# A change to a kernel

A Trainium2 kernel in Tile. Each change is traced through the code before it is run; then its result is given, and at the end why.

## The inputs

From the reference program:

~~~python
D_MODEL = 1024
BATCH = 1
SEQ = 256
DEPTH = 1
MEM_LEN = 256
SSM_WIDTH = 512
SSM_GROUP = 16
SSM_GROUPS = SSM_WIDTH // SSM_GROUP
SSM_STATE = 64
DSA_HEADS = 8
DSA_HEAD_DIM = 64
IDX_HEADS = 4
IDX_DIM = 64
IDX_TOPK_MAX = 256
Q_BLOCK = 128
MEM_HEADS = 4
MEM_HEAD_DIM = 128
N_BRANCHES = 3
ROPE_THETA = 10000.0
N_GROUPS = 4
EXPERTS_PER_GROUP = 8
N_EXPERTS = N_GROUPS * EXPERTS_PER_GROUP
TOP_K_EXPERTS = 2
EXPERT_FF = 512
EPS = 1e-6
IN_SPLITS = (SSM_WIDTH, DSA_HEADS * DSA_HEAD_DIM, DSA_HEAD_DIM, DSA_HEAD_DIM, IDX_HEADS * IDX_DIM, IDX_DIM, IDX_HEADS, MEM_HEADS * MEM_HEAD_DIM, N_BRANCHES * D_MODEL)
IN_COLS = sum(IN_SPLITS)
kernel_name = 'hybrid_s5_dsa_memxattn_hmoe'
F32 = jnp.float32
~~~

The reference program's inputs, by name, type and shape:

~~~text
x: float32 [1, 256, 1024]
mem: float32 [1, 256, 1024]
positions: int32 [1, 256]
g_mix: float32 [1, 1024]
g_mem: float32 [1, 1024]
w_in: float32 [1, 1024, 5060]
lam_re: float32 [1, 32, 64]
lam_im: float32 [1, 32, 64]
log_dt: float32 [1, 32]
b_re: float32 [1, 32, 64, 16]
b_im: float32 [1, 32, 64, 16]
c_re: float32 [1, 32, 16, 64]
c_im: float32 [1, 32, 16, 64]
d_skip: float32 [1, 512]
w_glu: float32 [1, 512, 512]
g_q: float32 [1, 64]
g_k: float32 [1, 64]
g_qm: float32 [1, 128]
g_km: float32 [1, 128]
w_mem_kv: float32 [1, 1024, 1024]
w_up_ssm: float32 [1, 512, 1024]
w_up_dsa: float32 [1, 512, 1024]
w_up_mem: float32 [1, 512, 1024]
w_out: float32 [1, 1024, 1024]
g_ffn: float32 [1, 1024]
w_group: float32 [1, 1024, 4]
b_group: float32 [1, 4]
w_expert: float32 [1, 1024, 32]
b_expert: float32 [1, 4, 8]
w_gate: float32 [1, 32, 1024, 512]
w_up: float32 [1, 32, 1024, 512]
w_down: float32 [1, 32, 512, 1024]
~~~

## The kernel

This version passes the check below. Parts that the changes do not touch are left out, as marked.

~~~python
from contextlib import ExitStack
import numpy as np
import concourse.bass as bass
import concourse.tile as tile
from concourse import mybir
from concourse._compat import with_exitstack
F32 = mybir.dt.float32
F32R = mybir.dt.float32r
BF16 = mybir.dt.bfloat16
I32 = mybir.dt.int32
I16 = mybir.dt.int16
U16 = mybir.dt.uint16
AF = mybir.ActivationFunctionType
ALU = mybir.AluOpType
AX = mybir.AxisListType
PSUM = bass.MemoryType.PSUM
D = 1024
T = 256
EPS = 1e-6
NE = 32
FF = 512
CAP = 32
# ... lines 23 to 26 left out
CW2 = float((np.array([TWO_PI - CW1], np.float32).view(np.uint32) & np.uint32(0xFFFFF000)).view(np.float32)[0])
CW3 = TWO_PI - CW1 - CW2
NEG = -3.0e38
MARK = -3.4e38
# ... lines 31 to 36 stand in the diff
def _offsets(widths):
    off, o = {}, 0
    for k, w in widths.items():
# ... lines 40 to 51 stand in the diff
    dbg = dbg or {}
    V, G, S, PE, SP = nc.vector, nc.gpsimd, nc.scalar, nc.tensor, nc.sync
    def dump(name, ap):
        if name in dbg:
            SP.dma_start(dbg[name], ap)
    def dump_sum(name, hi, lo):
        if name in dbg:
            t = sl(23, 0, 1024, b=4, t=T)
            V.tensor_tensor(t, hi, lo, ALU.add)
            SP.dma_start(dbg[name], t)
    pool = ctx.enter_context(tc.tile_pool(name="pool", bufs=1))
    arena = pool.tile([128, len(FIXED), SLOT], F32, name="arena")
    cur = {}
    def new(s, dt=F32):
# ... lines 66 to 71 stand in the diff
        n = int(np.prod(shape))
        v = misc[:, used[0]:used[0] + n]
        used[0] += n
        assert used[0] <= MISC, used[0]
        return v if len(shape) == 1 else v.rearrange("p (a b) -> p a b", a=shape[0])
    def sl(s, off, n, /, **dims):
        v = (cur[s] if s in GEN else arena[:, FIXED.index(s)])[:, off:off + n]
        if dims:
            names = list(dims)
            v = v.rearrange("p (" + " ".join(names) + ") -> p " + " ".join(names), **{k: dims[k] for k in names[:-1]})
        return v
    def ec(k):
        return early[:, E_OFF[k][0]:E_OFF[k][1]]
    ident, iota, halfpi = ec("ident"), ec("iota"), ec("halfpi")
# ... lines 86 to 93 left out
    def at():
        return AT.tile([128, 512], F32, tag="at", name="at")
    x_tok = sl(0, 0, 2048, t=2, d=D)
    for s_ in (1, 2, 3, 4):
        new(s_, F32R)
    for s_ in (5, 6, 13, 18, 24):
        new(s_)
    hT = [sl(s, 0, 2048, k=8, t=T) for s in (1, 2)]
    mT = [sl(s, 0, 2048, k=8, t=T) for s in (3, 4)]
    xT_raw, mT_raw = sl(5, 0, 2048, k=8, t=T), sl(6, 0, 2048, k=8, t=T)
    RAW, SPL = (7, 8, 9), (10, 11, 12)
# ... lines 105 to 111 left out
    def pair_of(n):
        if n not in made:
            new(places[n], F32R)
            made[n] = [sl(places[n], 1024 * i, 1024, k=4, t=T) for i in range(2)]
        return made[n]
    toks = [sl(*at_, 1024, t=2, c=512) for at_ in ((0, 0), (0, 1024), (13, 1024))]
    qT, qiT = sl(14, 0, 1024, k=4, t=T), sl(14, 1024, 512, k=2, t=T)
    kbd = sl(14, 1536, 512)
    a_tok, kibd, sneg = sl(15, 0, 904, t=2, c=452), sl(15, 904, 512), sl(15, 1416, 512, t=2, s=T)
    kmT, qmT = sl(16, 0, 1024, k=4, t=T), sl(16, 1024, 1024, k=4, t=T)
    vm, uT = sl(17, 0, 1024, t=2, c=512), sl(17, 1024, 1024, k=4, t=T)
    lC, lAB = sl(18, 0, 1024).rearrange("p (g k h) -> p g k h", g=16, k=2), \
        sl(18, 1024, 1024).rearrange("p (q w s) -> p q w s", q=4, w=2)
    mem_tok = sl(22, 0, 2048, t=2, d=D)
    sms = [sl(22, 1024 * i, 1024, h=4, s=T) for i in range(2)]
# ... lines 127 to 134 stand in the diff
    def job(name, lhs, srcs, w, evac):
        j = dict(name=name, lhs=lhs, srcs=srcs, w=w, evac=evac, kts=4 * len(srcs), w2={}, ps=None, done=False)
        jobs.append(j)
        for i in range(2 * len(srcs)):
            if i % 2 == 0:
                halves_q.append((j, i // 2))
            quarters.append((j, i, len(halves_q) - 1))
        return j
    nload = [0]
    def load_half(n):
# ... lines 145 to 151 stand in the diff
            return
        j, i, hc = quarters[q]
        load_half(hc)
        w = j["w"]
        src = sl(RAW[hc % 3], 2 * w * (i % 2), 2 * w)
        new(SPL[q % 3], F32R)
# ... lines 158 to 164 stand in the diff
        j, i, _ = quarters[q]
        if j["ps"] is None:
            j["ps"] = [pj() for _ in range(2)]
# ... lines 168 to 176 stand in the diff
                PE.matmul(ps, lhsT=lh, rhs=lo[:, k], start=False, stop=False)
                PE.matmul(ps, lhsT=ll, rhs=hi[:, k], start=False, stop=kt == j["kts"] - 1)
        if 2 * i + 2 == j["kts"]:
# ... lines 180 to 182 left out
            j["done"] = True
    rx, rm, rxh = mi(2), mi(2), mi(2)
    def scaled(dst, r):
# ... lines 186 to 188 left out
    def gated(n, nh):
        def ev(tt, ps):
            S.activation(gate(n)[:, tt, 512 * nh:512 * nh + 512], ps, AF.Tanh, scale=rxh[:, tt:tt + 1])
        return ev
    def halves(ap):
        return [ap[:, 0:4, :], ap[:, 4:8, :]]
# ... lines 195 to 197 left out
    def merge(n, nh, first):
        def ev(tt, ps):
            gt = gate(n)[:, tt, 512 * nh:512 * nh + 512]
            m = mg[:, tt, 512 * nh:512 * nh + 512]
            if first:
                V.scalar_tensor_tensor(m, gt, 1.0, ps, ALU.add, ALU.mult)
            else:
                V.scalar_tensor_tensor(gt, gt, 1.0, ps, ALU.add, ALU.mult)
                (V if n == "s" else G).tensor_tensor(m, m, gt, ALU.add)
        return ev
    def glu_ev(tt, ps):
        S.activation(tg[:, tt, :], ps, AF.Tanh, scale=0.5)
    def out_ev(nh):
        def ev(tt, ps):
            xs = x_tok[:, tt, 512 * nh:512 * nh + 512]
            V.scalar_tensor_tensor(xs, ps, 0.5, xs, ALU.mult, ALU.add)
        return ev
    Ju = job("u", hT, halves(A["w_u"]), 512, scaled(toks[0], rx))
    Ja = job("a", hT, halves(A["w_a"]), 452, scaled(a_tok, rx))
    Jq = job("q", hT, halves(A["w_q"]), 512, scaled(toks[1], rx))
# ... lines 218 to 245 stand in the diff
    def sumsq(dst, src):
        for tt in range(2):
            S.activation(junk, src[:, tt, :], AF.Square, accum_out=dst[:, tt:tt + 1])
    def inv_sqrt(v, n):
# ... lines 250 to 258 stand in the diff
    def reduce_angle(a, k):
        V.tensor_scalar(k, a, 1.0 / TWO_PI, MAGIC, ALU.mult, ALU.add)
        V.tensor_scalar(k, k, MAGIC, None, ALU.subtract)
        for c in (CW1, CW2, CW3):
            V.scalar_tensor_tensor(a, k, -c, a, ALU.mult, ALU.add)
        V.tensor_scalar(a, a, PI_LO, -PI_LO, ALU.min, ALU.max)
    turn, rdec = mi(16), mi(16)
    def ssm_params():
        sc = [sl(23, 520 + 16 * i, 16) for i in range(12)]
        lre, lim = ec("lre"), ec("lim")
        dt, are, th, thk, sth, cth, ar, ai, nn, t1, cr, ci = sc
# ... lines 270 to 276 left out
        S.activation(cth, thk, AF.Sin, scale=-1.0, bias=halfpi)
# ... lines 278 to 296 left out
        t2 = sl(21, 1024, 256, g=16, h=16)
# ... lines 298 to 314 left out
    for n_, nm in enumerate("qki"):
        rope_t[nm] = [sl(23, 768 + 256 * n_ + 128 * i, 128, t=2, c=64) for i in range(2)]
    def positions():
        V.tensor_copy(pc_f, posc)
        def parts(src, n, o):
            r = src.bitcast(U16).rearrange("p (n two) -> p n two", two=2)
            s = src.bitcast(I16).rearrange("p (n two) -> p n two", two=2)
            lo, hi = sl(13, o, n), sl(13, o + n, n)
# ... lines 323 to 327 left out
        for tt in range(2):
# ... lines 329 to 336 left out
        for tt in range(2):
            V.tensor_scalar_mul(ang[:, tt, :], ec("inv"), pc_f[:, tt:tt + 1])
# ... lines 339 to 341 left out
        S.activation(cos_t, angk, AF.Sin, scale=-1.0, bias=halfpi)
# ... lines 343 to 367 left out
    def head_rms(src, nh, dh, sq, slot, gb=None):
# ... lines 369 to 376 left out
    def cols(tt):
        return slice(tt * 128, tt * 128 + 128)
    def transposed(src, n):
        ps = tp()
# ... lines 381 to 386 left out
    def tables(hb):
# ... lines 388 to 393 left out
        G.tensor_scalar(k, k, 1.0, -MAGIC, ALU.mult, ALU.add)
        G.tensor_tensor(m, m, k, ALU.subtract)
        S.activation(b["st"], m, AF.Sin, scale=6.283185)
        S.activation(b["ct"], m, AF.Abs)
        S.activation(b["ct"], b["ct"], AF.Sin, scale=-6.283185, bias=halfpi)
    def ssm():
        yield from ssm_params()
        tables(0)
# ... lines 402 to 409 stand in the diff
            blk, rp = hb // 2, hb % 2
            if rp == 0:
                ps = tp()
                for w in range(2):
# ... lines 414 to 422 stand in the diff
                    PE.matmul(ps[:, 256 * j:256 * j + 256], lhsT=lAB[:, 2 * rp + j, w, :], rhs=uT[:, blk, :],
                              start=True, stop=True)
            RE, IM = (p.rearrange("p (j t) -> p j t", j=2) for p in (RE, IM))
# ... lines 426 to 455 left out
                V.scalar_tensor_tensor(uT[:, blk, :], uT[:, blk, :], ec("dskip")[:, blk:blk + 1], yps[:, 0:T],
                                       ALU.mult, ALU.add)
# ... lines 458 to 460 left out
        hi, lo = pair_of("ysp")
# ... lines 462 to 465 left out
        for tt in range(2):
# ... lines 467 to 469 left out
            hi, lo = (v[:, :, cols(tt)] for v in pair_of("ys"))
# ... lines 471 to 474 left out
    mx, ssum = mi(16), mi(16)
# ... lines 476 to 485 left out
    def p_transposed(sm, PT):
        for kt in range(2):
            ps = tp()
            for j in range(4):
                PE.transpose(ps[:, 128 * j:128 * j + 128], sm[:, j, kt * 128:kt * 128 + 128], ident)
            S.copy(PT[:, kt], ps.rearrange("p (b t) -> p b t", b=4))
    def y_split(n, h, c, ps):
        hi, lo = (v[:, h, c] for v in pair_of("y" + n))
        S.copy(hi, ps)
# ... lines 495 to 504 stand in the diff
        for tt in range(2):
            c = cols(tt)
            qk = sl(22, 512 * tt, 512, h=8, d=64)
            tmp = sl(22, 1024, 512)
            rope(qk[:, 0:5, :], a_tok[:, tt, 128:448].rearrange("p (h d) -> p h d", h=5), rope_t["i"], tt, 5, tmp)
            G.tensor_copy(qk[:, 5, :], qk[:, 4, :])
# ... lines 511 to 524 left out
        for tt in range(2):
# ... lines 526 to 541 left out
        for tt in range(2):
# ... lines 543 to 550 left out
        dump("sneg", sneg)
        yield Jq
        for tt in range(2):
            src = toks[1][:, tt, :].rearrange("p (h d) -> p h d", h=8)
            head_rms(src, 8, 64, sl(22, 512 * tt, 512), tt)
            yield 1.5
            qr = sl(22, 512 * tt, 512, h=8, d=64)
# ... lines 558 to 565 stand in the diff
            for h4 in range(2):
                sm, PT = sms[h4], PTs[h4]
                m = mx[:, 8 + 4 * h4:12 + 4 * h4]
                for i in range(2):
                    ps = at()
                    PE.matmul(ps, lhsT=qT[:, 2 * h4 + i, cols(tt)], rhs=kbd, start=True, stop=True)
                    for o in range(2):
                        V.tensor_tensor_reduce(sm[:, 2 * i + o, :], ps[:, 256 * o:256 * o + 256], sneg[:, tt, :], 1.0,
# ... lines 574 to 580 left out
                for i in range(2):
                    for o in range(2):
                        for kt in range(2):
                            PE.matmul(ps[64 * o:64 * o + 64, i, :], lhsT=v_tok[:, kt, :], rhs=PT[:, kt, 2 * i + o, :],
                                      start=kt == 0, stop=kt == 1)
                y_split("d", slice(2 * h4, 2 * h4 + 2), cols(tt), ps)
                yield 0.4
        dump_sum("ydT", *pair_of("yd"))
        for J, tok, dst, g in ((Jkm, toks[0], kmT, "gkm"), (Jqm, toks[2], qmT, "gqm")):
            yield J
            for tt in range(2):
# ... lines 592 to 602 stand in the diff
                    PE.matmul(ps[:, 256 * i:256 * i + 256], lhsT=qmT[:, 2 * h2 + i, cols(tt)], rhs=kmT[:, 2 * h2 + i, :],
                              start=True, stop=True)
                pv = ps.rearrange("p (h s) -> p h s", h=2)
                V.tensor_reduce(m[:, 2 * h2:2 * h2 + 2], pv, AX.X, ALU.max)
                S.copy(sm[:, 2 * h2:2 * h2 + 2, :], pv)
# ... lines 608 to 623 stand in the diff
                new(s_, F32R)
                mgT.append(sl(s_, 0, 2048, k=8, t=T))
        for tt in range(2):
            ps = transposed(mg[:, tt, 512 * nh:512 * nh + 512], 4).rearrange("p (b t) -> p b t", b=4)
# ... lines 628 to 634 stand in the diff
            if not ready:
                return
            g = min(ready, key=lambda g: g[1])
            try:
                r = next(g[0])
            except StopIteration:
                gens.remove(g)
                continue
            if isinstance(r, dict):
                g[2] = r
            else:
                g[1] += r
                g[2] = None
                budget -= r
    def drain(gen_done):
        while any(g[0] is gen_done for g in gens):
            n = len(gens)
# ... lines 652 to 663 stand in the diff
        s = RING[n % len(RING)]
        new(s)
        chunk_at[n] = sl(s, 0, SLOT)
        return chunk_at[n]
    def feed(upto):
        while fed[0] < min(upto, len(allc)):
            c = allc[fed[0]]
# ... lines 671 to 680 stand in the diff
            g = next((g for g in gens if g[0] is gen), None)
            if g is None or (g[2] is not None and not g[2]["done"]):
                return
            try:
                r = next(gen)
            except StopIteration:
                gens.remove(g)
                return
            g[2] = r if isinstance(r, dict) else None
    x2T_ = []
    def x2_T(nh):
        if not x2T_:
            new(24)
            x2T_.append(sl(24, 0, 2048, k=8, t=T))
        x2T = x2T_[0]
# ... lines 696 to 812 stand in the diff
    PE.matmul(pps[:, 1, :], lhsT=lc("tri"), rhs=asg_f[:, 1, :], start=False, stop=True)
# ... lines 814 to 820 stand in the diff
    cmax, nro = mi(1)[0:1], mi(1)[0:1].bitcast(I32)
    V.tensor_reduce(cmax, cps, AX.X, ALU.max)
    V.tensor_scalar(cmax, cmax, 1.0 / CAP, -0.5 / CAP - 0.5, ALU.mult, ALU.add)
    V.tensor_scalar(cmax, cmax, MAGIC, None, ALU.add)
# ... lines 825 to 864 stand in the diff
                    PE.matmul(gu[32 * q:32 * q + 32, :], lhsT=xe[:, kt, 32 * j:32 * j + 32],
                              rhs=w[:, kt % 4, 256 * (q % 2):256 * (q % 2) + 256], start=kt == 0, stop=kt == 7,
# ... lines 867 to 919 stand in the diff
    def rows8(m):
        return np.ascontiguousarray(m.reshape(128, 8, -1))
    def tiles(m):
        return np.ascontiguousarray(m.reshape(-1, 128, m.shape[1]).transpose(1, 0, 2))
    def rep(v):
        return np.broadcast_to(v.reshape(1, -1), (128, v.size))
    def pairs(m):
        m = m.reshape(16, 2, *m.shape[1:])
        return np.moveaxis(m, 0, 2).reshape(128, 16, *m.shape[3:])
# ... lines 929 to 942 stand in the diff
    }
    cr, ci = (i[n][0].transpose(0, 2, 1) for n in ("c_re", "c_im"))
    bc = [pairs(m).reshape(128, -1) for m in (i["b_re"][0], i["b_im"][0], cr, ci)]
# ... lines 946 to 951 stand in the diff
        "w_qm": rows8(w[:, 1476:1988]),
        "w_g": np.stack([rows8(w[:, 1988 + 512 * j:1988 + 512 * j + 512]) for j in range(6)]),
        "w_km": rows8(i["w_mem_kv"][0][:, :512]), "w_vm": rows8(i["w_mem_kv"][0][:, 512:]),
        "w_glu": tiles(i["w_glu"][0]),
# ... lines 956 to 962 stand in the diff
def kernel(**inputs):
    import concourse.bacc as bacc
    from concourse.bass_utils import run_bass_kernel_spmd
    arrays = layout(**inputs)
    nc = bacc.Bacc("TRN2", target_bir_lowering=False, num_devices=1)
# ... lines 968 to 974 stand in the diff
~~~

## The check

Each version is built for the chip and then run in the instruction-level simulator with its race detector on. The run must end, and the outputs must be finite and agree with the reference within bounds. A version can fail by a data race, a semaphore race, a deadlock, NaN or inf, wrong values, a read of memory that it has not written, or a refusal by the build. The simulator fills memory that was never written with NaN and refuses most reads of bytes that still belong to an earlier tile. Tile gives a tile its slot at its first write; tiles of one tag take their slots in the order in which the code first writes them, while other ready work may be reordered; a deadlock over slots is found when the kernel is built.

## Change 1, to the kernel above

~~~diff
--- before.py
+++ after.py
@@ -31,6 +31,7 @@
 THR = -3.35e38
 MS = 128.0 ** -0.5
 SLOT = 2048
+PAR = dict(b=[3.4], pm=4, a0=0.0, s0=0.0, m0=5.0, warm=12)
 NSLOT = 25
 GEN = (1, 2, 3, 4, 5, 6, 10, 11, 12, 13, 18, 24)
 FIXED = [s for s in range(NSLOT) if s not in GEN]
@@ -40,12 +41,12 @@
         off[k] = (o, o + w)
         o += w
     return off, o
-_EARLY = dict(gmix=8, gmem=8, halfpi=1, mask4=4, dskip=4, lre=16, lim=16, ldt=16, inv=32, iota=256, ident=128, gq=64,
+_EARLY = dict(halfpi=1, mask4=4, dskip=4, lre=16, lim=16, ldt=16, inv=32, iota=256, ident=128, gq=64,
               gk=64, gqm=128, gkm=128)
-_LATE = dict(gffn=8, bias=36, wr=288, tri=128, ones=128)
+_LATE = dict(gffn=8, gff=8, bias=36, wr=288, tri=128, ones=128)
 E_OFF, E_END = _offsets(_EARLY)
 L_OFF, L_END = _offsets(_LATE)
-MISC = 7 * 256 - E_END
+MISC = 7 * 256 - E_END - 16
 @with_exitstack
 def hybrid_kernel(ctx: ExitStack, tc: tile.TileContext, A: dict, out: bass.AP, dbg=None):
     nc = tc.nc
@@ -66,6 +67,7 @@
         if s in GEN:
             cur[s] = pool.tile([128, SLOT], dt, tag=f"s{s}", name=f"s{s}")
     early = pool.tile([128, E_END], F32, name="early")
+    g8 = pool.tile([128, 2, 8], F32, name="g8")
     misc = pool.tile([128, MISC], F32, name="misc")
     used = [0]
     def mi(*shape):
@@ -127,8 +129,13 @@
     PTs = [sl(23, 1024 * i, 1024).rearrange("p (k h q) -> p k h q", k=2, h=4) for i in range(2)]
     caus, cneg = sl(24, 0, 512, t=2, s=T), sl(24, 512, 512, t=2, s=T)
     Zp = [sl(24, 1024 + 512 * i, 512).rearrange("p (g r h) -> p g r h", g=16, r=2) for i in range(2)]
-    SP.dma_start(early, A["early"])
+    SP.dma_start(g8, A["g8"])
     SP.dma_start(xT_raw[:, 0:4], A["xT"][:, 0:4])
+    warm = sl(24, 0, 512).bitcast(BF16)
+    G.memset(warm, 0.0)
+    wps = at()
+    for _ in range(PAR["warm"]):
+        PE.matmul(wps, lhsT=warm[:, 0:128], rhs=warm[:, 0:512], start=True, stop=True)
     jobs = []
     quarters = []
     halves_q = []
@@ -145,7 +152,11 @@
         while nload[0] <= n and nload[0] < len(halves_q):
             j, i = halves_q[nload[0]]
             dst = sl(RAW[nload[0] % 3], 0, 4 * j["w"], k=4, w=j["w"])
-            SP.dma_start(dst, j["srcs"][i])
+            if nload[0] == 0:
+                for k in range(0, 4, 2):
+                    SP.dma_start(dst[:, k:k + 2], j["srcs"][i][:, k:k + 2])
+            else:
+                SP.dma_start(dst, j["srcs"][i])
             nload[0] += 1
     def split(q):
         if q >= len(quarters):
@@ -158,7 +169,7 @@
         hi, lo = (sl(SPL[q % 3], 1024 * n, 2 * w) for n in range(2))
         j["w2"][i] = [v.rearrange("p (k w) -> p k w", k=2) for v in (hi, lo)]
         S.copy(hi, src)
-        (G if q % 4 == 3 else V).tensor_tensor(lo, src, hi, ALU.subtract)
+        (G if q % PAR['pm'] == PAR['pm'] - 1 else V).tensor_tensor(lo, src, hi, ALU.subtract)
         if i % 2 == 1:
             load_half(hc + 3)
     def product(q):
@@ -168,9 +179,10 @@
         w = j["w"]
         hi, lo = j["w2"][i]
         lhs = j["lhs"]() if callable(j["lhs"]) else j["lhs"]
-        for k in range(2):
-            kt = 2 * i + k
-            for tt in range(2):
+        last = 2 * i + 2 == j["kts"]
+        for k, tt in [(k, tt) for tt in range(2) for k in range(2)] if last else \
+                [(k, tt) for k in range(2) for tt in range(2)]:
+                kt = 2 * i + k
                 ps = j["ps"][tt][:, :w]
                 lh, ll = (lhs[n][:, kt, tt * 128:tt * 128 + 128] for n in range(2))
                 PE.matmul(ps, lhsT=lh, rhs=hi[:, k], start=kt == 0, stop=False)
@@ -218,28 +230,32 @@
     Jkm = job("km", mT, halves(A["w_km"]), 512, scaled(toks[0], rm))
     Jvm = job("vm", mT, halves(A["w_vm"]), 512, scaled(vm, rm))
     Jqm = job("qm", hT, halves(A["w_qm"]), 512, scaled(toks[2], rx))
-    for n, b in (("d", 1), ("m", 2), ("s", 0)):
-        for nh in range(2):
-            Jgate = job("g" + n, hT, halves(A["w_g"][2 * b + nh]), 512, gated(n, nh))
-    Jd = [job("d", lambda: pair_of("yd"), [A["w_upb"][1, nh]], 512, merge("d", nh, True)) for nh in range(2)]
+    def gates(n, b):
+        return [job("g" + n, hT, halves(A["w_g"][2 * b + nh]), 512, gated(n, nh)) for nh in range(2)]
+    def ups(n, b):
+        return [job(n, lambda: pair_of("y" + n), [A["w_upb"][b, nh]], 512, merge(n, nh, n == "d")) for nh in range(2)]
+    Jgd, Jgm = gates("d", 1), gates("m", 2)
+    Jd, Jm = ups("d", 1), ups("m", 2)
+    Jgs = gates("s", 0)
     Jglu = job("glu", lambda: pair_of("ysp"), [A["w_glu"]], 512, glu_ev)
-    Jm = [job("m", lambda: pair_of("ym"), [A["w_upb"][2, nh]], 512, merge("m", nh, False)) for nh in range(2)]
-    Js = [job("s", lambda: pair_of("ys"), [A["w_upb"][0, nh]], 512, merge("s", nh, False)) for nh in range(2)]
+    Js = ups("s", 0)
     Jo = [job("o", mgT, halves(A["w_o"][nh]), 512, out_ev(nh)) for nh in range(2)]
     load_half(0)
     SP.dma_start(xT_raw[:, 4:8], A["xT"][:, 4:8])
     load_half(1)
+    SP.dma_start(early, A["early"])
     SP.dma_start(x_tok, A["x"].rearrange("(t p) d -> p t d", p=128))
+    posr, posc = sl(23, 256, 256).bitcast(I32), sl(23, 512, 2).bitcast(I32)
+    SP.dma_start(sl(21, 0, 1024), A["ssm_bc"])
     load_half(2)
-    posr, posc = sl(23, 256, 256).bitcast(I32), sl(23, 512, 2).bitcast(I32)
     SP.dma_start(posr, A["pos_row"])
     SP.dma_start(posc, A["pos_col"])
     bre, bim, cre, cim = (sl(21, 256 * i, 256, g=16, h=16) for i in range(4))
-    SP.dma_start(sl(21, 0, 1024), A["ssm_bc"])
     SP.dma_start(mT_raw, A["memT"])
     SP.dma_start(mem_tok, A["mem"].rearrange("(t p) d -> p t d", p=128))
     def split_T(dst, raw, g):
         for k in range(8):
+            yield 0.4
             S.activation(dst[0][:, k], raw[:, k], AF.Copy, scale=g[:, k:k + 1])
             V.scalar_tensor_tensor(dst[1][:, k], raw[:, k], g[:, k:k + 1], dst[0][:, k], ALU.mult, ALU.subtract)
     junk = sl(23, 1536, 512).bitcast(BF16)
@@ -250,9 +266,9 @@
         V.tensor_scalar(v, v, 1.0 / n, EPS, ALU.mult, ALU.add)
         S.activation(v, v, AF.Sqrt)
         V.reciprocal(v, v)
-    split_T(hT, xT_raw, ec("gmix"))
-    split(0)
-    split(1)
+    for n_, _ in enumerate(split_T(hT, xT_raw, g8[:, 0])):
+        if n_ in (1, 3):
+            split(n_ // 2)
     sumsq(rx, x_tok)
     inv_sqrt(rx, D)
     V.tensor_scalar_mul(rxh, rx, 0.5)
@@ -402,8 +418,8 @@
         yield Ju
         for tt in range(2):
             ps = transposed(toks[0][:, tt, :], 4)
-            V.tensor_copy(uT[:, :, cols(tt)], ps.rearrange("p (b t) -> p b t", b=4))
-        yield 1.3
+            S.copy(uT[:, :, cols(tt)], ps.rearrange("p (b t) -> p b t", b=4))
+        yield 0.1
         yps = None
         for hb in range(8):
             b = hbuf[hb % 2]
@@ -414,9 +430,9 @@
                     PE.transpose(ps[:, 128 * w:128 * w + 128], Zp[w].rearrange("p g r h -> p (g r h)")[
                         :, 128 * blk:128 * blk + 128], ident)
                 for q in range(4):
-                    V.tensor_scalar_mul(lAB[:, q].rearrange("p w s -> p (w s)"), ps[:, 0:256],
-                                        ec("mask4")[:, q:q + 1])
-                yield 1.4
+                    S.activation(lAB[:, q].rearrange("p w s -> p (w s)"), ps[:, 0:256], AF.Copy,
+                                 scale=ec("mask4")[:, q:q + 1])
+                yield 0.1
             RE, IM = at(), at()
             for w, ps in ((0, RE), (1, IM)):
                 for j in range(2):
@@ -495,10 +511,6 @@
         V.tensor_tensor(lo, ps, hi, ALU.subtract)
     def attention():
         yield from positions()
-        split_T(mT, mT_raw, ec("gmem"))
-        sumsq(rm, mem_tok)
-        inv_sqrt(rm, D)
-        yield 3.0
         G.memset(kbd, 0.0)
         G.memset(kibd, 0.0)
         yield Ja
@@ -558,8 +570,8 @@
             rope(qr, src, rope_t["q"], tt, 8, sl(22, 1024 + 512 * tt, 512))
             yield 1.9
             ps = transposed(sl(22, 512 * tt, 512), 4)
-            V.tensor_copy(qT[:, :, cols(tt)], ps.rearrange("p (b t) -> p b t", b=4))
-            yield 0.6
+            S.copy(qT[:, :, cols(tt)], ps.rearrange("p (b t) -> p b t", b=4))
+            yield 0.1
         dump("qT", qT)
         v_tok = a_tok[:, :, 64:128]
         for tt in range(2):
@@ -592,11 +604,12 @@
                 head_rms(tok[:, tt, :].rearrange("p (h d) -> p h d", h=4), 4, 128, sl(22, 512 * tt, 512), tt, ec(g))
                 yield 1.4
                 ps = transposed(tok[:, tt, :], 4)
-                V.tensor_copy(dst[:, :, cols(tt)], ps.rearrange("p (b t) -> p b t", b=4))
-                yield 0.6
+                S.copy(dst[:, :, cols(tt)], ps.rearrange("p (b t) -> p b t", b=4))
+                yield 0.1
         yield Jvm
-        for tt in range(2):
-            sm, PT, m = sms[tt], PTs[tt], mx[:, 8 + 4 * tt:12 + 4 * tt]
+        PT = sl(23, 0, 2048).rearrange("p (k h q) -> p k h q", k=2, h=4)
+        for tt in range(2):
+            sm, m = sms[tt], mx[:, 8 + 4 * tt:12 + 4 * tt]
             for h2 in range(2):
                 ps = at()
                 for i in range(2):
@@ -608,16 +621,22 @@
                 yield 0.6
             softmax(sm, m, MS)
             yield 0.5
-            p_transposed(sm, PT)
+            p_transposed(sm, PT[:, :, :, cols(tt)])
             yield 0.1
-            ps = at().rearrange("p (h t) -> p h t", h=4)
-            for h in range(4):
+        for h2 in range(2):
+            ps = at().rearrange("p (h t) -> p h t", h=2)
+            for i in range(2):
+                h = 2 * h2 + i
                 for kt in range(2):
-                    PE.matmul(ps[:, h, :], lhsT=vm[:, kt, 128 * h:128 * h + 128], rhs=PT[:, kt, h, :], start=kt == 0,
+                    PE.matmul(ps[:, i, :], lhsT=vm[:, kt, 128 * h:128 * h + 128], rhs=PT[:, kt, h, :], start=kt == 0,
                               stop=kt == 1)
-            y_split("m", slice(0, 4), cols(tt), ps)
+            y_split("m", slice(2 * h2, 2 * h2 + 2), slice(0, T), ps)
             yield 0.6
         dump_sum("ymT", *pair_of("ym"))
+    def memory():
+        sumsq(rm, mem_tok)
+        inv_sqrt(rm, D)
+        yield from split_T(mT, mT_raw, g8[:, 1])
     def merged_T(nh):
         if not mgT:
             for s_ in (5, 6):
@@ -628,7 +647,7 @@
             o = [mgT[n][:, 4 * nh:4 * nh + 4, cols(tt)] for n in range(2)]
             S.copy(o[0], ps)
             V.tensor_tensor(o[1], ps, o[0], ALU.subtract)
-    gens = [[attention(), 0.0, None], [ssm(), 0.0, None]]
+    gens = [[attention(), PAR['a0'], None], [ssm(), PAR['s0'], None], [memory(), PAR['m0'], None]]
     def advance(budget):
         while budget > 0:
             ready = [g for g in gens if g[2] is None or g[2]["done"]]
@@ -652,12 +671,14 @@
             advance(0.1)
             if len(gens) == n and all(g[2] is not None and not g[2]["done"] for g in gens):
                 return
-    RING = (1, 2, 19, 20, 21, 15, 23, 13, 3, 4, 7, 8, 9, 10, 11, 12, 5, 6, 24)
-    def chunks(src):
+    RING = (15, 23, 13, 3, 1, 2, 19, 20, 21, 18, 4, 16, 7, 8, 9, 10, 11, 12, 5, 6, 24)
+    def chunks(src, by_columns=False):
         g, u = (src(n).rearrange("(p k) f -> p k f", k=8) for n in ("w_gate", "w_up"))
         d = src("w_down").rearrange("(h b p) d -> p h b d", h=2, b=2)
-        return [v[:, 4 * i:4 * i + 4, :] for i in range(2) for v in (g, u)] + [d[:, i] for i in range(2)]
-    allc = [c for e in range(NE) for c in chunks(lambda n: A[n][e])]
+        dc = src("w_down").rearrange("(f p) d -> p f d", p=128)
+        return [v[:, 4 * i:4 * i + 4, :] for i in range(2) for v in (g, u)] + \
+            ([dc[:, :, 512 * i:512 * i + 512] for i in range(2)] if by_columns else [d[:, i] for i in range(2)])
+    allc = [c for e in range(NE) for c in chunks(lambda n: A[n][e], e == NE - 1)]
     fed = [0]
     chunk_at = {}
     def place(n):
@@ -671,10 +692,9 @@
             SP.dma_start(place(fed[0]).rearrange("p (k w) -> p k w", k=c.shape[1]), c)
             fed[0] += 1
     late = sl(14, 0, L_END)
-    gfr = sl(14, 1024, 1024)
     def lc(k):
         return late[:, L_OFF[k][0]:L_OFF[k][1]]
-    att, stt = gens[0][0], gens[1][0]
+    att, stt, mmt = (g[0] for g in gens)
     x_back = [False]
     def finish(gen):
         while True:
@@ -696,117 +716,94 @@
         for tt in range(2):
             ps = transposed(x_tok[:, tt, 512 * nh:512 * nh + 512], 4).rearrange("p (b t) -> p b t", b=4)
             (S.copy if tt else V.tensor_copy)(x2T[:, 4 * nh:4 * nh + 4, cols(tt)], ps)
+    ssq4 = mi(4)
+    def x2_half(nh):
+        x2_T(nh)
+        for tt in range(2):
+            S.activation(sl(22, 0, 512), x_tok[:, tt, 512 * nh:512 * nh + 512], AF.Square,
+                         accum_out=ssq4[:, 2 * nh + tt:2 * nh + tt + 1])
+    def logits(nh):
+        for kt in range(4 * nh, 4 * nh + 4):
+            PE.matmul(lps, lhsT=wr[:, kt, :], rhs=x2T_[0][:, kt, :], start=kt == 0, stop=kt == 7)
     for q in range(len(quarters)):
         j, i, _ = quarters[q]
+        if j is Jkm and i == 0:
+            finish(mmt)
         if j is Jd[0] and i == 0:
             finish(att)
             SP.dma_start(x_tok, A["x"].rearrange("(t p) d -> p t d", p=128))
             SP.dma_start(late, A["late"])
-            SP.dma_start(gfr, A["g_row"])
-        if j is Jglu and i == 0:
-            finish(stt)
-        if j is Js[0] and i == 0:
+            wr = lc("wr").rearrange("p (k w) -> p k w", k=8)
+            G.tensor_tensor(wr, wr, lc("gffn").unsqueeze(2).to_broadcast([128, 8, 36]), ALU.mult)
+        if j is Jglu and i == 0 or j is Js[0] and i == 0:
             finish(stt)
         if j is Jo[0] and i == 2:
             merged_T(1)
+            feed(12)
         split(q + 2)
         product(q)
         if gens:
-            advance(2.4 if q % 4 == 1 else 1.3)
+            advance(PAR['b'][min(q // 8, len(PAR['b']) - 1)] - (0 if q % PAR['pm'] == PAR['pm'] - 1 else 1.13))
         if j is Js[1] and i == 0:
             merged_T(0)
-        if j is Jo[1] and i == 0:
-            x2_T(0)
-        if j is Jd[0] and i == 0:
-            feed(2)
-        if j is Jm[0] and i == 0:
-            feed(7)
-        if j is Js[0] and i == 0:
-            feed(9)
-        if j is Jo[0] and i == 0:
-            feed(10)
-    feed(18)
+        if j is Jo[1] and i == 1:
+            x2_half(0)
+        for jj, n in ((Jd[1], 1), (Jgs[0], 4), (Jglu, 9), (Js[0], 10), (Jo[0], 11)):
+            if j is jj and i == 0:
+                feed(n)
+    feed(20)
     dump("x2", x_tok)
-    rto = [0]
-    new(18)
+    rto = [600]
     def rt(*shape):
         n = 2 * int(np.prod(shape, initial=1))
-        v = sl(18, rto[0], n)
+        v = sl(14, rto[0], n)
         rto[0] += n
-        assert rto[0] <= 1024
+        assert rto[0] <= 1216
         if not shape:
             return v
         names = ["t", "a", "b"][:1 + len(shape)]
         return v.rearrange("p (" + " ".join(names) + ") -> p " + " ".join(names), t=2,
                            **({"a": shape[0]} if len(shape) > 1 else {}))
-    ssq = rt()
-    for tt in range(2):
-        S.activation(sl(17, 0, 1024), x_tok[:, tt, :], AF.Square, accum_out=ssq[:, tt:tt + 1])
-    inv_sqrt(ssq, D)
-    r2 = ssq
-    x2_T(1)
-    wr = lc("wr").rearrange("p (k w) -> p k w", k=8)
-    V.tensor_tensor(wr, wr, lc("gffn").unsqueeze(2).to_broadcast([128, 8, 36]), ALU.mult)
+    r2, lgp, lst, mk = rt(), rt(16), rt(8), rt(16)
+    elr, lst2, elp = rt(32), rt(8), rt(16)
+    for t in (lgp, lst, lst2, elp):
+        G.memset(t, -1.0e30)
     lps = pj()[0:36, 0:256]
-    for kt in range(8):
-        PE.matmul(lps, lhsT=wr[:, kt, :], rhs=x2T_[0][:, kt, :], start=kt == 0, stop=kt == 7)
-    lgT = sl(17, 1024, 256)[0:36]
+    logits(0)
+    x2_half(1)
+    V.tensor_tensor(r2, ssq4[:, 0:2], ssq4[:, 2:4], ALU.add)
+    inv_sqrt(r2, D)
+    logits(1)
+    feed(21)
+    lgT = sl(22, 1024, 256)[0:36]
     V.tensor_copy(lgT, lps)
-    lg = rt(36)
     tps = tp()[:, 0:72].rearrange("p (t w) -> p t w", t=2)
     for tt in range(2):
         PE.transpose(tps[:, tt, :], lgT[:, cols(tt)], ident[0:36, 0:36])
-        V.scalar_tensor_tensor(lg[:, tt, :], tps[:, tt, :], r2[:, tt:tt + 1], lc("bias"), ALU.mult, ALU.add)
-    dump("lg", lg)
-    h2 = sl(16, 0, 2048, t=2, d=D)
-    for tt in range(2):
-        V.scalar_tensor_tensor(h2[:, tt, :].rearrange("q (k p) -> q p k", k=8),
-                               x_tok[:, tt, :].rearrange("q (p k) -> q p k", k=8), r2[:, tt:tt + 1],
-                               gfr.rearrange("q (p k) -> q p k", k=8), ALU.mult, ALU.mult)
-    gl, el = lg[:, :, 0:4], lg[:, :, 4:36].rearrange("p t (g e) -> p t g e", g=4)
-    gm, ge, gsum, oh, idx = rt(), rt(4), rt(), rt(4), rt()
-    i4 = iota[:, 0:4].unsqueeze(1).to_broadcast([128, 2, 4])
+        V.scalar_tensor_tensor(lgp[:, tt, 0:4], tps[:, tt, 0:4], r2[:, tt:tt + 1], lc("bias")[:, 0:4], ALU.mult, ALU.add)
+        V.scalar_tensor_tensor(elr[:, tt], tps[:, tt, 4:36], r2[:, tt:tt + 1], lc("bias")[:, 4:36], ALU.mult, ALU.add)
     def b_(t, n):
         return t.unsqueeze(2).to_broadcast([128, 2, n])
-    V.tensor_reduce(gm, gl, AX.X, ALU.max)
-    V.tensor_tensor(ge, gl, b_(gm, 4), ALU.subtract)
-    S.activation(ge, ge, AF.Exp)
-    V.tensor_reduce(gsum, ge, AX.X, ALU.add)
-    V.reciprocal(gsum, gsum)
-    V.tensor_scalar(oh, ge, 1.0, -99.0, ALU.is_ge, ALU.mult)
-    V.tensor_tensor(oh, oh, i4, ALU.add)
-    V.tensor_reduce(idx, oh, AX.X, ALU.min)
-    V.tensor_scalar(idx, idx, 99.0, None, ALU.add)
-    V.tensor_tensor(oh, i4, b_(idx, 4), ALU.is_equal)
-    esel, etmp = rt(8), rt(4, 8)
-    V.tensor_tensor(etmp, el, oh.unsqueeze(3).to_broadcast([128, 2, 4, 8]), ALU.mult)
-    V.tensor_reduce(esel, etmp.rearrange("p t g e -> p t e g"), AX.X, ALU.add)
-    em, ex = rt(), rt(16)
-    V.tensor_reduce(em, esel, AX.X, ALU.max)
-    V.tensor_tensor(esel, esel, b_(em, 8), ALU.subtract)
-    G.memset(ex, -5.0)
-    S.activation(ex[:, :, 0:8], esel, AF.Exp)
-    top, pair, mk, esum = rt(8), rt(8), rt(16), rt()
-    G.memset(pair, -5.0)
+    gl, el = lgp[:, :, 0:4], elr.rearrange("p t (g e) -> p t g e", g=4)
+    oh = rt(4)
+    V.tensor_reduce(lst[:, :, 0], gl, AX.X, ALU.max)
     for tt in range(2):
-        V.max(out=top[:, tt, :], in_=ex[:, tt, 0:8])
-    V.tensor_copy(pair[:, :, 0:2], top[:, :, 0:2])
+        V.match_replace(out=mk[:, tt, :], in_to_replace=lst[:, tt, :], in_values=lgp[:, tt, :], imm_value=MARK)
+    V.tensor_scalar(oh, mk[:, :, 0:4], THR, None, ALU.is_le)
+    ohb = oh.unsqueeze(3).to_broadcast([128, 2, 4, 8])
+    etmp, top, sel = rt(4, 8), rt(8), rt(8)
+    V.tensor_tensor(etmp, el, ohb, ALU.mult)
+    V.tensor_reduce(elp[:, :, 0:8], etmp.rearrange("p t g e -> p t e g"), AX.X, ALU.add)
     for tt in range(2):
-        V.match_replace(out=mk[:, tt, :], in_to_replace=pair[:, tt, :], in_values=ex[:, tt, :], imm_value=-9.0)
-    sel, wsel = rt(8), rt(8)
-    V.tensor_scalar(sel, mk[:, :, 0:8], -8.0, None, ALU.is_le)
-    V.tensor_tensor(esum, top[:, :, 0], top[:, :, 1], ALU.add)
-    V.reciprocal(esum, esum)
-    V.tensor_tensor(esum, esum, gsum, ALU.mult)
-    V.tensor_tensor(wsel, ex[:, :, 0:8], b_(esum, 8), ALU.mult)
-    V.tensor_tensor(wsel, wsel, sel, ALU.mult)
+        V.max(out=top[:, tt, :], in_=elp[:, tt, 0:8])
+    V.tensor_copy(lst2[:, :, 0:2], top[:, :, 0:2])
+    for tt in range(2):
+        V.match_replace(out=mk[:, tt, :], in_to_replace=lst2[:, tt, :], in_values=elp[:, tt, :], imm_value=MARK)
+    V.tensor_scalar(sel, mk[:, :, 0:8], THR, None, ALU.is_le)
     asg, cw, slot = rt(4, 8), rt(4, 8), rt(32)
-    ohb = oh.unsqueeze(3).to_broadcast([128, 2, 4, 8])
     V.tensor_tensor(asg, ohb, sel.unsqueeze(2).to_broadcast([128, 2, 4, 8]), ALU.mult)
-    V.tensor_tensor(cw, ohb, wsel.unsqueeze(2).to_broadcast([128, 2, 4, 8]), ALU.mult)
     asg_f = asg.rearrange("p t g e -> p t (g e)")
     cw_f = cw.rearrange("p t g e -> p t (g e)")
-    dump("cw", cw_f)
     pps = tp()[:, 0:64].rearrange("p (t e) -> p t e", t=2)
     PE.matmul(pps[:, 0, :], lhsT=lc("tri"), rhs=asg_f[:, 0, :], start=True, stop=True)
     PE.matmul(pps[:, 1, :], lhsT=lc("ones"), rhs=asg_f[:, 0, :], start=True, stop=False)
@@ -814,7 +811,21 @@
     V.tensor_scalar(slot, asg_f, 1.0, -1000.0, ALU.subtract, ALU.mult)
     V.tensor_tensor(slot, slot, pps, ALU.add)
     dump("slot", slot)
-    both = sl(17, 1280, 32)
+    def weights_of_tokens():
+        ge, ex, gsum, esum = rt(4), rt(8), rt(), rt()
+        V.tensor_tensor(ge, gl, b_(lst[:, :, 0], 4), ALU.subtract)
+        S.activation(ge, ge, AF.Exp)
+        V.tensor_reduce(gsum, ge, AX.X, ALU.add)
+        V.tensor_tensor(ex, elp[:, :, 0:8], b_(top[:, :, 0], 8), ALU.subtract)
+        S.activation(ex, ex, AF.Exp)
+        V.tensor_tensor(ex, ex, sel, ALU.mult)
+        V.tensor_reduce(esum, ex, AX.X, ALU.add)
+        V.tensor_tensor(esum, esum, gsum, ALU.mult)
+        V.reciprocal(esum, esum)
+        V.tensor_tensor(ex, ex, b_(esum, 8), ALU.mult)
+        V.tensor_tensor(cw, ohb, ex.unsqueeze(2).to_broadcast([128, 2, 4, 8]), ALU.mult)
+        dump("cw", cw_f)
+    both = sl(22, 1280, 32)
     V.tensor_tensor(both, asg_f[:, 0, :], asg_f[:, 1, :], ALU.add)
     cps = at()[0:1, 0:32]
     PE.matmul(cps, lhsT=lc("ones")[:, 0:1], rhs=both, start=True, stop=True)
@@ -825,40 +836,51 @@
     V.tensor_scalar(cmax, cmax, MAGIC, None, ALU.subtract)
     V.tensor_copy(nro, cmax)
     pp.close()
-    XG = ctx.enter_context(tc.tile_pool(name="XG", bufs=1, space=PSUM))
-    GU = ctx.enter_context(tc.tile_pool(name="GU", bufs=2, space=PSUM))
-    DN = ctx.enter_context(tc.tile_pool(name="DN", bufs=1, space=PSUM))
-    T2 = ctx.enter_context(tc.tile_pool(name="T2", bufs=1, space=PSUM))
-    CB = ctx.enter_context(tc.tile_pool(name="CB", bufs=2, space=PSUM))
-    def group(n, slots, cws, weights, done):
+    ACC = ctx.enter_context(tc.tile_pool(name="ACC", bufs=1, space=PSUM))
+    W4 = ctx.enter_context(tc.tile_pool(name="W4", bufs=4, space=PSUM))
+    acc = ACC.tile([128, 2, D], F32, name="acc")
+    gff = mi(8)
+    V.tensor_copy(gff, lc("gff"))
+    def w4():
+        return W4.tile([128, 512], F32, tag="w4", name="w4")
+    Dm, Cm = (sl(14, 1216 + 256 * i, 256).rearrange("p (t e s) -> p t e s", t=2, e=4) for i in range(2))
+    Df, Cf = (v.rearrange("p t e s -> p t (e s)") for v in (Dm, Cm))
+    Y = sl(22, 0, 1024)
+    def group(n, slots, cws, weights, done, first=False, last=False, between=None, before_combine=None):
         b = n % 2
-        Dm, Cm = (sl(18, 1024 + 512 * b + 256 * i, 256).rearrange("p (t e s) -> p t e s", t=2, e=4) for i in range(2))
         sb = slots.unsqueeze(3).to_broadcast([128, 2, 4, CAP])
+        ib = iota[:, 0:CAP].unsqueeze(1).to_broadcast([128, 4, CAP])
+        for tt in range(2):
+            V.tensor_tensor(Cm[:, tt], ib, sb[:, tt], ALU.is_equal)
+            V.tensor_scalar_mul(Df[:, tt], Cf[:, tt], r2[:, tt:tt + 1])
+        xe = sl(17, 1024 * b, 1024, k=8, s=128)
+        for k4 in range(2):
+            xg = w4().rearrange("p (k s) -> p k s", k=4)
+            for k in range(4):
+                for tt in range(2):
+                    PE.matmul(xg[:, k, :], lhsT=x_tok[:, tt, 4 * k4 + k::8], rhs=Df[:, tt, :], start=tt == 0,
+                              stop=tt == 1)
+            V.tensor_tensor(xe[:, 4 * k4:4 * k4 + 4], xg,
+                            gff[:, 4 * k4:4 * k4 + 4].unsqueeze(2).to_broadcast([128, 4, 128]), ALU.mult)
+        if before_combine is not None:
+            before_combine()
         cwb = cws.unsqueeze(3).to_broadcast([128, 2, 4, CAP])
-        for tt in range(2):
-            ib = iota[:, 0:CAP].unsqueeze(1).to_broadcast([128, 4, CAP])
-            V.tensor_tensor(Dm[:, tt], ib, sb[:, tt], ALU.is_equal)
-            V.tensor_tensor(Cm[:, tt], Dm[:, tt], cwb[:, tt], ALU.mult)
-        xg = XG.tile([128, 8, 128], F32, tag="xg", name="xg")
-        Df = Dm.rearrange("p t e s -> p t (e s)")
-        Cf = Cm.rearrange("p t e s -> p t (e s)")
-        for kt in range(8):
-            for tt in range(2):
-                PE.matmul(xg[:, kt, :], lhsT=h2[:, tt, 128 * kt:128 * kt + 128], rhs=Df[:, tt, :], start=tt == 0,
-                          stop=tt == 1)
-        xe = sl(17, 1024 * b, 1024, k=8, s=128)
-        V.tensor_copy(xe[:, 0:4], xg[:, 0:4])
-        S.copy(xe[:, 4:8], xg[:, 4:8])
-        ctp = T2.tile([128, 2, 128], F32, tag="t2", name="t2")
-        for tt in range(2):
+        ctp = w4()[:, 0:256].rearrange("p (t q) -> p t q", t=2)
+        for tt in range(2):
+            V.tensor_tensor(Cm[:, tt], Cm[:, tt], cwb[:, tt], ALU.mult)
             PE.transpose(ctp[:, tt, :], Cf[:, tt, :], ident)
         CT = sl(14, 256 * b, 256, t=2, q=128)
         V.tensor_copy(CT, ctp)
-        Y = sl(22, 1024 * b, 1024)
+        def combine(nh):
+            for tt in range(2):
+                PE.matmul(acc[:, tt, 512 * nh:512 * nh + 512], lhsT=CT[:, tt, :], rhs=Y[:, 512 * nh:512 * nh + 512],
+                          start=first, stop=last)
         for j in range(4):
+            if between is not None and j == 2:
+                between()
             jb = j % 2
             wt = weights(j)
-            gu = GU.tile([128, 256], F32, tag="gu", name="gu")
+            gu = w4()[:, 0:256]
             for kt in range(8):
                 for q in range(4):
                     w = wt[2 * (kt // 4) + q // 2].rearrange("p (k w) -> p k w", k=4)
@@ -867,53 +889,68 @@
                               tile_position=(0, 32 * q))
                 if kt % 4 == 3:
                     done(j, kt // 4 * 2 + 2)
-            sg, hid = sl(14, 512 + 256 * jb, 256), sl(14, 1024 + 256 * jb, 256)[0:64]
+            sg, hid = sl(22, 1024 + 256 * jb, 256), sl(22, 1536 + 256 * jb, 256)[0:64]
             S.activation(sg[64:128, :], gu[0:64, :], AF.Silu)
             V.tensor_tensor(hid, gu[64:128, :], sg[64:128, :], ALU.mult)
-            htp = T2.tile([128, 2, 64], F32, tag="t2", name="t2")
+            htp = w4()[:, 0:128].rearrange("p (b s) -> p b s", b=2)
             for k in range(2):
                 PE.transpose(htp[:, k, :], hid[:, 128 * k:128 * k + 128], ident[0:64, 0:64])
-            hd = sl(14, 1536 + 128 * jb, 128, b=2, s=64)
+            hd = sl(14, 1728 + 128 * jb, 128, b=2, s=64)
             V.tensor_copy(hd, htp)
-            dn = DN.tile([128, 256], F32, tag="dn", name="dn")
-            for h in range(2):
-                w = wt[4 + h].rearrange("p (b d) -> p b d", b=2)
-                for k in range(2):
-                    for q in range(4):
-                        PE.matmul(dn[32 * q:32 * q + 32, :], lhsT=hd[:, k, 32 * h:32 * h + 32],
-                                  rhs=w[:, k, 256 * q:256 * q + 256], start=h + k == 0, stop=h + k == 2,
-                                  tile_position=(0, 32 * q))
-                done(j, 5 + h)
-            for q in range(4):
+            dn = w4()[:, 0:256]
+            by_columns = last and j == 3
+            def put(q):
                 (S.copy if q % 2 else V.tensor_copy)(Y[32 * j:32 * j + 32, 256 * q:256 * q + 256],
                                                      dn[32 * q:32 * q + 32, :])
-        for tt in range(2):
+            for c in range(2):
+                w = wt[4 + c].rearrange("p (b d) -> p b d", b=4 if by_columns else 2)
+                for k in range(4 if by_columns else 2):
+                    h, kb = (k // 2, k % 2) if by_columns else (c, k)
+                    for q in range(2 * c, 2 * c + 2) if by_columns else range(4):
+                        o = 256 * (q % 2) if by_columns else 256 * q
+                        PE.matmul(dn[32 * q:32 * q + 32, :], lhsT=hd[:, kb, 32 * h:32 * h + 32], rhs=w[:, k, o:o + 256],
+                                  start=h + kb == 0, stop=h + kb == 2, tile_position=(0, 32 * q))
+                done(j, 5 + c)
+                if by_columns:
+                    put(2 * c)
+                    put(2 * c + 1)
+                    combine(c)
+                    for tt in range(2):
+                        a = x_tok[:, tt, 512 * c:512 * c + 512]
+                        V.tensor_tensor(a, a, acc[:, tt, 512 * c:512 * c + 512], ALU.add)
+                        (SP if tt else nc.scalar).dma_start(
+                            out[128 * tt:128 * tt + 128, 512 * c:512 * c + 512], a)
+            if not by_columns:
+                for q in range(4):
+                    put(q)
+        if not last:
             for nh in range(2):
-                cb = CB.tile([128, 512], F32, tag="cb", name="cb")
-                PE.matmul(cb, lhsT=CT[:, tt, :], rhs=Y[:, 512 * nh:512 * nh + 512], start=True, stop=True)
-                a = x_tok[:, tt, 512 * nh:512 * nh + 512]
-                V.tensor_tensor(a, a, cb, ALU.add)
-    feed(len(RING))
+                combine(nh)
+    def late_weights(e0, j):
+        ws = []
+        for i, c in enumerate(chunks(lambda n: A[n][bass.ds(e0 + j, 1)].rearrange("o a b -> (o a) b"))):
+            s_ = SPARE[i]
+            new(s_)
+            ws.append(sl(s_, 0, SLOT))
+            SP.dma_start(ws[-1].rearrange("p (k w) -> p k w", k=c.shape[1]), c)
+        return ws
+    SPARE = [RING[n % len(RING)] for n in range(len(allc) - len(RING) - 9, len(allc) - len(RING) - 3)]
+    def more_rounds():
+        rounds = nc.values_load(nro[0:1, 0:1], min_val=0, max_val=T // CAP - 1)
+        with tc.For_i(0, rounds, 1):
+            with tc.For_i(0, NE, 4) as e0:
+                rot = sl(14, 512, 72).rearrange("p (t e) -> p t e", t=2)
+                for k, t in enumerate((slot, cw_f)):
+                    V.tensor_copy(rot[:, :, 0:32], t)
+                    V.tensor_scalar(rot[:, :, 32:36], t[:, :, 0:4], -float(CAP) if k == 0 else 0.0, None, ALU.add)
+                    V.tensor_copy(t, rot[:, :, 4:36])
+                group(0, slot[:, :, 28:32], cw_f[:, :, 28:32], lambda j: late_weights(e0, j), lambda j, i: None)
     for g in range(8):
         group(g, slot[:, :, 4 * g:4 * g + 4], cw_f[:, :, 4 * g:4 * g + 4],
               lambda j: [chunk_at[6 * (4 * g + j) + i] for i in range(6)],
-              lambda j, i: feed(6 * (4 * g + j) + i + len(RING)))
-    def late_weights(e0, j):
-        out = []
-        for i, c in enumerate(chunks(lambda n: A[n][bass.ds(e0 + j, 1)].rearrange("o a b -> (o a) b"))):
-            out.append(place(6 * j + i))
-            SP.dma_start(out[-1].rearrange("p (k w) -> p k w", k=c.shape[1]), c)
-        return out
-    rounds = nc.values_load(nro[0:1, 0:1], min_val=0, max_val=T // CAP - 1)
-    with tc.For_i(0, rounds, 1):
-        with tc.For_i(0, NE, 4) as e0:
-            rot = sl(14, 1792, 144).rearrange("p (k t e) -> p k t e", k=2, t=2)
-            for k, t in enumerate((slot, cw_f)):
-                V.tensor_copy(rot[:, k, :, 0:32], t)
-                V.tensor_scalar(rot[:, k, :, 32:36], t[:, :, 0:4], -float(CAP) if k == 0 else 0.0, None, ALU.add)
-                V.tensor_copy(t, rot[:, k, :, 4:36])
-            group(0, slot[:, :, 28:32], cw_f[:, :, 28:32], lambda j: late_weights(e0, j), lambda j, i: None)
-    SP.dma_start(out.rearrange("(t p) d -> p t d", p=128), x_tok)
+              lambda j, i: feed(6 * (4 * g + j) + i + len(RING)),
+              first=g == 0, last=g == 7, between=more_rounds if g == 7 else None,
+              before_combine=weights_of_tokens if g == 0 else None)
 def layout(**i):
     i = {k: np.asarray(v) for k, v in i.items()}
     w = i["w_in"][0]
@@ -929,14 +966,13 @@
     p = np.arange(128)
     f = np.float32
     s = {
-        "gmix": i["g_mix"][0].reshape(128, 8), "gmem": i["g_mem"][0].reshape(128, 8),
         "halfpi": np.full((128, 1), np.pi / 2, f), "mask4": (p[:, None] // 32 == np.arange(4)).astype(f),
         "dskip": i["d_skip"][0].reshape(4, 128).T, "lre": pairs(i["lam_re"][0]), "lim": pairs(i["lam_im"][0]),
         "ldt": pairs(np.repeat(i["log_dt"][0][:, None], 64, 1)),
         "inv": rep(f(1.0) / (f(10000.0) ** (np.arange(0, 64, 2, dtype=f) / f(64)))), "iota": rep(np.arange(256, dtype=f)),
         "ident": np.eye(128, dtype=f), "gq": rep(i["g_q"][0]), "gk": rep(i["g_k"][0]), "gqm": rep(i["g_qm"][0]),
         "gkm": rep(i["g_km"][0]),
-        "gffn": i["g_ffn"][0].reshape(8, 128).T,
+        "gff": i["g_ffn"][0].reshape(128, 8), "gffn": i["g_ffn"][0].reshape(8, 128).T,
         "bias": rep(np.concatenate([i["b_group"][0].ravel(), i["b_expert"][0].ravel()])),
         "wr": tiles(np.concatenate([i["w_group"][0], i["w_expert"][0]], 1)).reshape(128, -1),
         "tri": np.triu(np.ones((128, 128), f), 1), "ones": np.ones((128, 128), f),
@@ -946,6 +982,7 @@
     pos = i["positions"][0]
     r = {
         "early": np.concatenate([s[k] for k in _EARLY], 1), "late": np.concatenate([s[k] for k in _LATE], 1),
+        "g8": np.stack([i["g_mix"][0].reshape(128, 8), i["g_mem"][0].reshape(128, 8)], 1),
         "ssm_bc": np.concatenate(bc, 1), "x": i["x"][0], "xT": rows8(i["x"][0].T), "mem": i["mem"][0],
         "memT": rows8(i["mem"][0].T), "pos_row": np.broadcast_to(pos[None], (128, T)), "pos_col": pos.reshape(2, 128).T,
         "w_u": rows8(w[:, 0:512]), "w_q": rows8(w[:, 512:1024]), "w_a": rows8(w[:, 1024:1476]),
@@ -956,7 +993,6 @@
         "w_upb": np.stack([np.stack([tiles(i[n][0][:, 512 * h:512 * h + 512]) for h in range(2)])
                            for n in ("w_up_ssm", "w_up_dsa", "w_up_mem")]),
         "w_o": np.stack([tiles(i["w_out"][0][:, 512 * h:512 * h + 512]) for h in range(2)]),
-        "g_row": rep(i["g_ffn"][0]),
         "w_gate": i["w_gate"][0], "w_up": i["w_up"][0], "w_down": i["w_down"][0],
     }
     return {k: np.ascontiguousarray(v) for k, v in r.items()}
@@ -968,7 +1004,7 @@
     aps = {n: nc.dram_tensor(n, a.shape, mybir.dt.from_np(a.dtype), kind="ExternalInput").ap()
            for n, a in arrays.items()}
     out = nc.dram_tensor("out_0_dram", (T, D), F32, kind="ExternalOutput").ap()
-    with tile.TileContext(nc) as tc:
+    with tile.TileContext(nc, schedule_with_timeline_sim=True) as tc:
         hybrid_kernel(tc, aps, out)
     r = run_bass_kernel_spmd(nc, [arrays], core_ids=[0])
     return np.asarray(r.results[0]["out_0_dram"]).reshape(1, T, D)
~~~

### Trace

1. The hunks, in order.
- `PAR`, `_EARLY`, `_LATE`, `MISC`: gmix/gmem leave `early`, `gff` joins `late`, and a new tile `g8` [128,2,8] appears.
- Start: `g8` is loaded, a warm-up memset goes into slot 24, and 12 matmuls go into an AT tile.
- `load_half`/`split`/`product`: the first load is cut in two, the engine choice is parametrised, and the last quarter runs tt-outer.
- Jobs: gates d, m, then ups d, m, gates s, glu, ups s.
- `split_T` becomes a generator. The memory part leaves `attention` for a third generator, `memory`.
- Several evacuations move from V to S. The `m` attention uses one PT of 2048 columns.
- `RING` has 21 slots in a new order. The last expert's down weights come by columns.
- The router is rewritten in slot 14 from column 600.
- Expert phase: PSUM pools become ACC and W4, `Y` becomes one buffer, the extra rounds move inside group 7, and `SPARE` names their slots.
- `layout` and the TileContext argument change.

2. Is there room in `misc`? E_END is 1+4+4+48+32+256+128+64+64+128+128 = 857, so MISC = 1792-857-16 = 919. Before, E_END was 873 and MISC was 919. The new requests are ssq4 (4) and gff (8). Other `mi` calls are left out, so the total cannot be formed; growth is 12 columns.

3. Does the warm-up read unwritten bytes? `G.memset(warm, 0.0)` fills 1024 bf16 columns of slot 24, and the matmuls read 0:128 and 0:512. Each is start=True into one 512-column bank. Closed by the memset.

4. Reordered `product`: for each tt the first issue has kt == 0, which is never inside the last quarter when kts is 4 or 8 (last i is 1 or 3). Stop falls on kt = kts-1, still the last matmul for each tt bank. The indentation covers the loop body. It holds.

5. Can `mem_tok` (slot 22) be overwritten before `sumsq(rm, mem_tok)`? Attention writes slot 22 only after `yield Ja`, and Ja ends at product(7). The advances at q = 0..6 hold 6·2.27 + 3.4 = 17.0. Memory starts at 5.0 and is picked once the other two exceed 5 or are blocked, so even with a 3.0 overshoot each they absorb about 16. Its first step, which contains sumsq, therefore comes before Ja, given yields of the sizes printed; the yields inside `positions` and `ssm_params` are left out. `finish(mmt)` at Jkm closes the writes of mT before their readers.

6. Router space in slot 14: L_END = 8+8+36+288+128+128 = 596, below 600. The `rt` requests are 2+32+16+32+64+16+32+8+64+16+16+64+64+64 = 490, then 8+16+2+2 = 28. The end is 1118, under 1216. Dm/Cm take 1216..1728 and hd takes 1728..1984. CT (0..512) and rot (512..584) land on late constants whose readers come earlier; gff is copied to `misc` first. No overlap remains.

7. PSUM: `acc` is 2·1024·4 = 8 KiB, four banks, and W4 is four banks, eight in all after `pp.close()`. Each (tt, nh) of `acc` is its own bank, so group 0's start=True clears only that bank. Under the Trainium skill's PSUM page, later matmuls without the first flag add where the bit is set, so the sum across groups is sound.

8. Feeding the ring early: feed(9) at Jglu reaches slots 1, 2, 19, 20, 21 after Jgs has read hT and stt has finished. feed(12) puts chunk 11 into slot 16. Where gates, `mg` and the y pairs live is left out, so nothing is concluded there. feed(21) writes slot 24 after logits(1), the last reader of x2T.

9. Which slots do the extra rounds use, and are they free? `between=more_rounds if g == 7`, called at `if between is not None and j == 2:`, before `wt = weights(j)`. So expert 30 and expert 31 are still to be computed.
`len(allc)` is 32·6 = 192 and `len(RING)` is 21. `range(len(allc) - len(RING) - 9, len(allc) - len(RING) - 3)` is 162..167. 162 mod 21 = 15, so SPARE is ring positions 15..20: slots 10, 11, 12, 5, 6, 24. All six are in `GEN`.

10. What do those slots hold at that moment? Feeding runs 21 ahead: `feed(6 * (4 * g + j) + i + len(RING))`. First trip: g=0, j=0, i=2 gives feed(23), filling positions 0 and 1 again. Middle: g=6, j=3 (e=27) consumes chunks 162..167 and calls up to feed(162+6+21 = 189), so chunks 183..188 go to positions 15..20. Last before `between`: g=7, j=1 gives 6·29+6+21 = 201, so all 192 are fed.
Expert 30 reads chunks 180..185, expert 31 reads 186..191. So the slots of SPARE hold chunks 183..188, none yet read. The drained positions would be those of chunks 171..179, which are 3..11; SPARE has none of them.

11. What happens at `new(s_)` in `late_weights`? It makes a new tile of tag `s10`, in a pool with `bufs=1`. Its first write is `SP.dma_start(ws[-1]..., c)` inside both `tc.For_i` loops. The single slot belongs to chunk 183's tile until its readers finish. Those readers are the matmuls of `weights(2)`, `wt[3]`, written after `between()` returns, hence after the loops. The readers of chunk 183 cannot move before the loop's instructions: they write a `w4` tile (`gu`), and tiles of one tag take their slots in the order in which the code first writes them, those of the nested `group` first. So the DMA in the loop awaits a release lying behind that loop, and the code behind it awaits the loop's end. The wait arises at scheduling, whatever `rounds` is at run time, because the loop body is traced once regardless.

12. Could `feed` rescue this by having the chunk still unloaded? No: step 10 shows feed had reached 192 before j == 2. Could the slots be plain arena views, giving overwritten weights instead? No: FIXED excludes 5, 6, 10, 11, 12 and 24, and `place` also calls `new(s)` for them.

13. A second matter: `Y = sl(22, 0, 1024)` is now shared. By j == 2 group 7 has written rows 0..63; the nested `group(0, ...)` writes all 128 rows, and group 7's `combine(c)` then reads rows 0..63 from the nested group. With rounds ≥ 1 this gives wrong values; with rounds = 0 it does nothing. The mean load is 512/32 = 16 against CAP 32, so it is conditional. CT and xe differ by `b` (0 against 1), so those stand.

14. Output columns: `put` for c=0 copies q 0 and 1 after the k loop over four down blocks, with start at h+kb = 0 and stop at 2. The (h, kb) order is (0,0), (0,1), (1,0), (1,1). The stop flag comes early, and the PSUM page says the last flag has no effect on hardware. The four column strips are separate quadrants, so their clears do not meet.

15. Weighing: the slot cycle in 11 needs no particular data and is met while the kernel is built. The Y overwrite needs an overfull expert and a run. Forecast: the build stops on a deadlock over the tag slots of s10, s11, s12, s5, s6 and s24.

Verdict before the run: it deadlocks (chance of passing: 7 in 100).

### Result

The version deadlocked.

~~~text
DeadlockException: Deadlock detected!
Tile s10_4796 (needed by I-4736, BassTileLoopBlock from kernel.py::940) is waiting for a slot of tag 's10' (without tag= or offset=, a tile's tag is its name) of pool 'pool' (bufs=1); all of that tag's slots are held by s10_4509.
If the tiles on a line above must be live at the same time, raise bufs= for their tag or give some of them another tag.
  line 1007, in kernel: with tile.TileContext(nc, schedule_with_timeline_sim=True) as tc:
~~~

## Trying a fix

Steps 9 to 11 found this: s10_4796 is the loop's tile for SPARE[0], and s10_4509 holds chunk 183, read after the loop. SPARE must name drained chunks, 171 to 176. Step 13's shared Y needs its own columns too: drained slot 16.

~~~diff
--- before.py
+++ after.py
@@ -847,5 +847,5 @@
     Df, Cf = (v.rearrange("p t e s -> p t (e s)") for v in (Dm, Cm))
     Y = sl(22, 0, 1024)
-    def group(n, slots, cws, weights, done, first=False, last=False, between=None, before_combine=None):
+    def group(n, slots, cws, weights, done, first=False, last=False, between=None, before_combine=None, Y=Y):
         b = n % 2
         sb = slots.unsqueeze(3).to_broadcast([128, 2, 4, CAP])
@@ -935,5 +935,5 @@
             SP.dma_start(ws[-1].rearrange("p (k w) -> p k w", k=c.shape[1]), c)
         return ws
-    SPARE = [RING[n % len(RING)] for n in range(len(allc) - len(RING) - 9, len(allc) - len(RING) - 3)]
+    SPARE = [RING[n % len(RING)] for n in range(len(allc) - len(RING), len(allc) - len(RING) + 6)]
     def more_rounds():
         rounds = nc.values_load(nro[0:1, 0:1], min_val=0, max_val=T // CAP - 1)
@@ -945,5 +945,6 @@
                     V.tensor_scalar(rot[:, :, 32:36], t[:, :, 0:4], -float(CAP) if k == 0 else 0.0, None, ALU.add)
                     V.tensor_copy(t, rot[:, :, 4:36])
-                group(0, slot[:, :, 28:32], cw_f[:, :, 28:32], lambda j: late_weights(e0, j), lambda j, i: None)
+                group(0, slot[:, :, 28:32], cw_f[:, :, 28:32], lambda j: late_weights(e0, j), lambda j, i: None,
+                      Y=sl(16, 0, 1024))
     for g in range(8):
         group(g, slot[:, :, 4 * g:4 * g + 4], cw_f[:, :, 4 * g:4 * g + 4],
~~~

SPARE becomes slots 3, 1, 2, 19, 20, 21. Their last chunks belong to experts 28 and 29, whose matmuls precede the loop, so the tag slots of 3, 1 and 2 can be released; 19, 20 and 21 are arena views and need no release. Slot 16 held chunk 179, also consumed, and no later chunk lands there, so rows 0 to 63 of the outer Y survive. No space is added. The remaining risk is a fault the build had hidden, such as the memory generator's order against slot 22 or a race resting on left-out lines. Chance of passing: 85 in 100.

The patched version passed the check.

The patched version passed, so the slot cycle is gone and no second fault showed in this check. The new `SPARE` cures it and keeps the extra rounds between experts 29 and 30, with the prefetch intact; it adds no wait on unread weights. The separate `Y` is sound by the code, but no run tested it alone, and whether `rounds` was above 0 is not shown. The patched version was not run on a chip.

## Why change 1 failed

The deciding rule, from the code and the build's refusal: a single-slot tag cannot be taken inside a loop while its holder's last reader is written behind that loop and cannot be reordered before it, as here, where that reader writes a `w4` tile whose turn comes after those of the nested `group`. In the first kernel the extra rounds stood after all eight groups, behind every weight reader, so the ring places that they took held only weights already used.

The shared `Y` breaks a second rule: a call nested in another call must not write a buffer that its caller has partly filled and reads later. The first kernel called `group` for the extra rounds only after group 7 had combined.

On a chip. The build stops while the instructions are being ordered, so no program exists and nothing reaches a chip.

The trace in hindsight. The forecast was right. Steps 9 to 11 decided it, and the result confirms them for one tag; the other five in step 15's list are not shown by the message.

A false statement, in step 14: "The stop flag comes early". The order it lists gives h+kb = 0, 1, 1, 2, so `stop=h + kb == 2` is true only at (1,1), the last block.

Step 5 rested on yields left out and an assumed 3.0 overshoot; steps 2 and 8 stopped at left-out lines. Step 8 also says that `stt` has finished by `feed(9)`, which the printed code does not show: `finish` also returns when the generator waits for a job that is not done, and `finish(stt)` is called again at `Js[0]`. The room in `misc` of step 2 was tested even by the build that deadlocked, since `assert used[0] <= MISC` runs while the kernel is traced, before the instructions are ordered. That build stopped before steps 5 and 8 could be tested in a run. The patched version then passed with those lines unchanged, so the check found no fault in them.

Step 13's overwrite of `Y` follows from the code but was never seen in a run. The patched version avoids it by giving the nested call slot 16, whose last chunk, 179, belongs to expert 29 and is read before the loop.

To carry over. When a loop that takes tiles of single-slot tags is moved into the middle of other work, list which chunk each of its slots holds at that point, prefetch included, and check that every reader of that chunk is written before the loop. Do the same for each buffer that the loop's body shares with the work around it.
